# A change to a kernel

A Trainium2 kernel in Tile for eight cores. Each change is traced through the code before it is run; then its result is given, and at the end why.

## The inputs

From the reference program:

~~~python
D_MODEL = 1024
BATCH = 1
SEQ = 1024
DEPTH = 2
GROUP_WIDTH = D_MODEL // 2
D_MIX = 3 * GROUP_WIDTH
BLOCK = 128
RMS_EPS = 1e-6
NEG_INF = -1e30
MLA_HEADS = 8
MLA_NOPE_DIM = 64
MLA_ROPE_DIM = 32
MLA_QK_DIM = MLA_NOPE_DIM + MLA_ROPE_DIM
MLA_V_DIM = 64
MLA_Q_LORA = 256
MLA_KV_LORA = 128
ROPE_THETA = 10000.0
CONV_DIM = GROUP_WIDTH
CONV_WIDTH = 3
SWA_HEADS = 8
SWA_KV_HEADS = 2
SWA_GROUP = SWA_HEADS // SWA_KV_HEADS
SWA_HEAD_DIM = 64
SWA_WINDOW = 128
IN_SPLITS = (
    MLA_Q_LORA, MLA_KV_LORA, MLA_ROPE_DIM, GROUP_WIDTH,
    CONV_DIM, CONV_DIM, CONV_DIM, GROUP_WIDTH,
    SWA_HEADS * SWA_HEAD_DIM, SWA_KV_HEADS * SWA_HEAD_DIM,
    SWA_KV_HEADS * SWA_HEAD_DIM, GROUP_WIDTH,
)
IN_COLS = sum(IN_SPLITS)
kernel_name = "hymba_mla_shortconv_swa_hybrid"
_drawn_inputs = setup_float32
def setup_float32(seed: int = 0) -> dict:
    key = jax.random.key(0)
    ks = jax.random.split(key, 14)
    f32 = jnp.float32
    def nrm(k, shape, scale):
        return jax.random.normal(k, shape, f32) * scale
    def gain(k, n):
        return 1.0 + 0.02 * jax.random.normal(k, (DEPTH, n), f32)
    return {
        "x": jax.random.normal(ks[0], (BATCH, SEQ, D_MODEL), f32),
        "norm_g": gain(ks[1], D_MODEL),
        "w_in": nrm(ks[2], (DEPTH, D_MODEL, IN_COLS), D_MODEL ** -0.5),
        "mla_q_a_norm": gain(ks[3], MLA_Q_LORA),
        "mla_w_qb": nrm(ks[4], (DEPTH, MLA_Q_LORA, MLA_HEADS * MLA_QK_DIM), MLA_Q_LORA ** -0.5),
        "mla_kv_a_norm": gain(ks[5], MLA_KV_LORA),
        "mla_w_kvb": nrm(ks[6], (DEPTH, MLA_KV_LORA, MLA_HEADS * (MLA_NOPE_DIM + MLA_V_DIM)), MLA_KV_LORA ** -0.5),
        "mla_q_norm": gain(ks[7], MLA_QK_DIM),
        "mla_k_norm": gain(ks[8], MLA_QK_DIM),
        "conv_w": nrm(ks[9], (DEPTH, CONV_WIDTH, CONV_DIM), CONV_WIDTH ** -0.5),
        "swa_q_norm": gain(ks[10], SWA_HEAD_DIM),
        "swa_k_norm": gain(ks[11], SWA_HEAD_DIM),
        "swa_sinks": nrm(ks[12], (DEPTH, SWA_HEADS), 0.5),
        "w_out": nrm(ks[13], (DEPTH, D_MIX, D_MODEL), D_MIX ** -0.5),
    }
def setup_float32(seed=0):
    import zlib
    import numpy as np
    out = dict(_drawn_inputs(seed))
    spreads = {}
    factors = {'norm_g': 2.693,
     'mla_q_a_norm': 8.0,
     'mla_kv_a_norm': 8.0,
     'mla_q_norm': 8.0,
     'mla_k_norm': 8.0,
     'swa_q_norm': 8.0,
     'swa_k_norm': 8.0,
     'swa_sinks': 200.0}
    for name, (base, spread) in spreads.items():
        noise = np.random.default_rng([zlib.crc32(name.encode()), seed]).standard_normal(out[name].shape)
        drawn = base * np.exp(spread * noise) if base else spread * noise
        out[name] = __import__('jax').numpy.asarray(drawn.astype(out[name].dtype))
    for name, factor in factors.items():
        out[name] = (out[name] * factor).astype(out[name].dtype)
    return out
def setup_inputs():
    return {k: jnp.asarray(v).astype(jnp.bfloat16) for k, v in setup_float32(0).items()}
~~~

## The kernel

This version passes the check below. Parts that the changes do not touch are left out, as marked.

~~~python
import numpy as np
import ml_dtypes
import concourse.bass as bass
import concourse.tile as tile
from concourse import mybir
from concourse.libnrt import PhysicalAddress, get_dma_mask_from_physical, logical_to_physical_core_id
from concourse.kernels.custom_comms.operand import DstId, remote_transfer
A = mybir.AluOpType
F = mybir.ActivationFunctionType
BF = mybir.dt.bfloat16
H = mybir.dt.float16
F32 = mybir.dt.float32
X = mybir.AxisListType.X
POOL = mybir.EngineType.Pool
GROUPS = [list(range(8))]
EPS = 1e-6
NEG = -1e30
bf16 = ml_dtypes.bfloat16
def input_shard_spec():
    return {"x": (None, ("core_a", "core_b", "hbm"), None)}
def _tables():
    t = {}
# ... lines 23 to 34 left out
    bias = np.zeros((4, 128, 4, 256), np.float32)
# ... lines 36 to 50 left out
def kernel(tc, ins, outs):
    nc = tc.nc
    T = _tables()
    D = {n: nc.inline_tensor(v, name="tab_" + n) for n, v in T.items()}
    out = outs[0][0]
    x_in = ins["x"][0]
    w_in, w_out = ins["w_in"], ins["w_out"]
    pid = nc.sync.partition_id()
    par = pid % 2
    vpid = nc.vector.partition_id()
    from contextlib import ExitStack
    with ExitStack() as es:
        cp = es.enter_context(tc.sbuf_pool(name="const", bufs=1))
        wp = es.enter_context(tc.sbuf_pool(name="w", bufs=1))
        ap_ = es.enter_context(tc.sbuf_pool(name="act", bufs=1))
        sp = es.enter_context(tc.sbuf_pool(name="small", bufs=2))
        pp = es.enter_context(tc.psum_pool(name="ps", bufs=1))
        nc.scalar.preload_act_table_set("natural_log_exp_and_others")
        def psF(shape, dt=F32):
            return pp.tile(shape, dt, name="psF", tag="F", bufs=8)
        x_bf = ap_.tile([128, 1024], BF, name="x_bf")
        nc.sync.dma_start(out=x_bf[:], in_=x_in)
        gx = cp.tile([128, 2, 1024], BF, name="gx")
        nc.scalar.dma_start(out=gx[:, 0, :], in_=ins["norm_g"][0:1, :].to_broadcast([128, 1024]))
        S_ = K()
        S_.ga = cp.tile([128, 6], BF, name="ga")
        nc.scalar.dma_start(out=S_.ga[:, 0:4], in_=ins["mla_q_a_norm"].rearrange("l (c p) -> p (l c)", p=128))
        nc.scalar.dma_start(out=S_.ga[:, 4:6], in_=ins["mla_kv_a_norm"].rearrange("l p -> p l"))
        c128 = cp.tile([128, 4, 128], BF, name="c128")
        nc.scalar.dma_start(out=c128[:].rearrange("p a b -> p (a b)"), in_=D["c128"][:, :])
        ident, blk, maskq, maskt = (c128[:, i, :] for i in range(4))
        ident16 = cp.tile([128, 128], H, name="ident16")
        nc.vector.tensor_copy(out=ident16[:], in_=ident)
        epst = cp.tile([128, 1], F32, name="epst")
        nc.vector.memset(epst[:], EPS)
        onec = cp.tile([128, 1], BF, name="onec")
        nc.vector.memset(onec[:], 1.0)
        rope = cp.tile([128, 65], F32, name="rope")
        flag = rope[:, 64:65]
        bias = [cp.tile([128, 4, 256], BF, name=f"bias{b}") for b in range(2)]
        W = [K(), K()]
        prev_dma = []
        def wload(out, in_, eng=None):
            d = (eng or nc.sync).dma_start(out=out, in_=in_)
            if len(prev_dma) >= 4:
                tc.add_manual_dep(d.ins, prev_dma[-4].ins.name,
                                  mybir.DependencyInfo(mybir.DependencyClass.Sync, mybir.DependencyReason.DATA),
                                  reason="pace")
            prev_dma.append(d)
            return d
        def load_weights(l, part):
            w = W[l]
            win = w_in[l].rearrange("(k p) n -> p k n", p=128)
            if part == 0:
                w.lat = wp.tile([128, 8, 416], BF, name=f"wlat{l}")
                w.qb = wp.tile([128, 2, 768], BF, name=f"wqb{l}")
                w.kvb = wp.tile([128, 1024], BF, name=f"wkvb{l}")
# ... lines 108 to 111 left out
            elif part == 1:
                w.sq = wp.tile([128, 8, 256], BF, name=f"wsq{l}", tag="wsq")
                w.skv = wp.tile([128, 8, 2, 64], BF, name=f"wskv{l}", tag="wskv")
                w.sg = wp.tile([128, 8, 256], BF, name=f"wsg{l}", tag="wsg")
                w.c = wp.tile([128, 8, 4, 256], BF, name=f"wc{l}", tag="wc")
                w.gm = wp.tile([128, 8, 512], BF, name=f"wgm{l}", tag="wgm", bufs=1)
                def half(dst, col):
                    for i in range(2):
                        wload(dst[:, 4 * i:4 * i + 4], win[:, 4 * i:4 * i + 4, bass.ds(col + par * 256, 256)])
                def ld_gm():
                    for i in range(4):
                        wload(w.gm[:, 2 * i:2 * i + 2], win[:, 2 * i:2 * i + 2, 416:928])
# ... lines 124 to 140 left out
            else:
                w.o = wp.tile([128, 8, 1024], BF, name=f"wo{l}", tag="wo", bufs=2)
# ... lines 143 to 149 left out
        def small_dmas():
            e = nc.sync
            S_.gq = cp.tile([128, 2, 32], BF, name="gq")
            S_.gk = cp.tile([128, 2, 32], BF, name="gk")
            S_.gc = cp.tile([64, 2, 2], BF, name="gc")
            S_.cw = cp.tile([128, 2, 2, 3], BF, name="cw")
            S_.gs = cp.tile([128, 2, 2], BF, name="gs")
            S_.sink = cp.tile([128, 2, 4], BF, name="sink")
# ... lines 158 to 176 left out
        def prep_lat():
            gaf = cp.tile([128, 2, 3], F32, name="gaf")
            nc.vector.tensor_copy(out=gaf[:, :, 0:2], in_=S_.ga[:, 0:4].rearrange("p (l c) -> p l c", l=2))
            nc.vector.tensor_copy(out=gaf[:, :, 2], in_=S_.ga[:, 4:6])
            for l in range(2):
                W[l].glf = gaf[:, l, :]
        def prep_small():
            sc = float(96 ** -0.5)
            g = nc.gpsimd
            cc, ss_ = rope[:, 0:32], rope[:, 32:64]
            gqf = cp.tile([128, 2, 32], F32, name="gqf")
            g.tensor_scalar(out=gqf[:], in0=S_.gq[:], scalar1=sc, scalar2=None, op0=A.mult)
            T4 = cp.tile([128, 2, 4, 32], F32, name="T4")
            for l in range(2):
                for i, src in ((0, gqf), (2, S_.gk)):
                    g.tensor_tensor(out=T4[:, l, i, :], in0=src[:, l, :], in1=cc, op=A.mult)
                    g.tensor_tensor(out=T4[:, l, i + 1, 0:16], in0=src[:, l, 16:32], in1=ss_[:, 0:16], op=A.mult)
                    g.tensor_tensor(out=T4[:, l, i + 1, 16:32], in0=src[:, l, 0:16], in1=ss_[:, 16:32], op=A.mult)
            for l in range(2):
                W[l].t1, W[l].t2, W[l].k1, W[l].k2 = (T4[:, l, i, :] for i in range(4))
        def prep_small2():
            sc = float(96 ** -0.5)
            g = nc.gpsimd
            gcol = cp.tile([96, 2], F32, name="gcol")
            g.memset(gcol[64:96, :], 1.0)
            gcf = cp.tile([64, 2], F32, name="gcf")
            g.tensor_scalar(out=gcf[:], in0=S_.gc[:, :, 0], scalar1=sc, scalar2=None, op0=A.mult)
            g.tensor_tensor(out=gcol[0:64, :], in0=gcf[:], in1=S_.gc[:, :, 1], op=A.mult)
            gsw = cp.tile([128, 2], F32, name="gsw_")
            g.tensor_scalar(out=gsw[:], in0=S_.gs[:, :, 0], scalar1=0.125, scalar2=None, op0=A.mult)
            gsw2 = cp.tile([128, 2], F32, name="gsw2")
            g.tensor_tensor(out=gsw2[:], in0=gsw[:], in1=S_.gs[:, :, 1], op=A.mult)
            nsink = cp.tile([128, 2, 4], F32, name="nsink")
# ... lines 210 to 213 left out
            cwf = cp.tile([128, 2, 2, 3], F32, name="cwf")
# ... lines 215 to 221 left out
        def prep_diag(l):
            w = W[l]
            w.dg = cp.tile([128, 2, 3, 128], H, name=f"dg{l}")
            for m in range(2):
                for j in range(3):
                    nc.gpsimd.tensor_scalar(out=w.dg[:, m, j, :], in0=ident16[:], scalar1=w.cwf[:, m, j:j + 1],
                                            scalar2=None, op0=A.mult)
        def load_bias():
            bidx = (7 - pid) // 6
            nc.sync.dma_start(out=bias[1][:].rearrange("p a b -> p (a b)"), in_=D["bias"][bass.ds(par * 128, 128), :])
            nc.sync.dma_start(out=bias[0][:].rearrange("p a b -> p (a b)"),
                              in_=D["bias"][bass.ds((bidx * 2 + par) * 128, 128), :])
# ... lines 234 to 241 left out
        def rsqrt(out_, in_, scale, bias_ap):
            t = sp.tile(list(in_.shape), F32, name="rs_t", tag=f"rs{in_.shape[-1]}")
            nc.scalar.activation(out=t[:], in_=in_, func=F.Ln, bias=bias_ap, scale=scale)
            nc.scalar.activation(out=out_, in_=t[:], func=F.Exp, scale=-0.5)
        def arms():
            for arm in tc.SwitchCoreId([POOL], n=512):
                me = arm.logical % 8
                base = arm.logical - me
                def target(r, arm=arm, base=base):
                    pd = logical_to_physical_core_id(base + r, arm.node_id_4, trn_type="TRN2")
                    return PhysicalAddress.from_phys(pd), get_dma_mask_from_physical(arm.pa.phys, pd)
                yield me, target, arm
        def low8(mask):
            bits = [b for b in range(16) if mask >> b & 1]
            assert len(bits) >= 8
            return sum(1 << b for b in bits[:8])
        def pair_send(name, dst, dst_slot, src_of):
            with tc.collective(replica_groups=GROUPS, shared_outs=[dst[:]], sems=1, stream="pair",
                               alternate_barrier_sems=True) as cc:
                for me, target, arm in arms():
# ... lines 262 to 268 left out
                    cc.remote_dma_fused(tr)
                cc.wait_inc(cc.sems[0], 16, acquire=[dst[:]], expected_ns=2500)
        def one_send(dst, src, to, stream, wide=False):
            with tc.collective(replica_groups=GROUPS, shared_outs=[dst[:]], sems=1, stream=stream,
                               alternate_barrier_sems=True) as cc:
                for me, target, arm in arms():
                    pa, mask = target(to(me))
                    assert not wide or mask.bit_count() == 16
                    cc.remote_dma_fused([remote_transfer(
                        dst_ids=[DstId(rid=pa.rid, pnc=pa.pnc)], dma_engine_mask=mask if wide else low8(mask),
                        remote_sem=cc.sems[0].sem, src=src[:], dst=dst[:])])
                cc.wait_inc(cc.sems[0], 16 if wide else 8, acquire=[dst[:]], expected_ns=2500)
        def chip(dst, src, **pat):
            with tc.collective(replica_groups=GROUPS, shared_outs=[dst[:]], sems=1, stream="chip",
                               alternate_barrier_sems=True) as cc:
                n = cc.remote_dma_broadcast_einops(dst[:], src[:], remote_sem=cc.sems[0], **pat)
                cc.wait_inc(cc.sems[0], n, acquire=[dst[:]])
        qkv_s = ap_.tile([128, 8, 258], H, name="qkv_s")
        nc.vector.memset(qkv_s[:, :, 256:258], 1.0)
        kTm = ap_.tile([128, 1024], H, name="kTm")
        nc.vector.memset(kTm[96:97, :], 1.0)
        tpar = nc.tensor.partition_id() % 2
        E_ = mybir.EngineType
        es.enter_context(tc.manual_schedule(engines={E_.PE, E_.Activation, E_.DVE, E_.Pool}))
        def gate_a(ps, shape):
            xc = ap_.tile(shape, H, name="gxc", tag="gxc", bufs=3)
            nc.vector.tensor_scalar(out=xc[:], in0=ps, scalar1=-40.0, scalar2=None, op0=A.max)
            return xc
        def gate_b(xc, shape):
            t = ap_.tile(shape, F32, name="gt", tag="gt", bufs=1)
            nc.scalar.activation(out=t[:], in_=xc[:], func=F.Exp, scale=-1.0)
            nc.scalar.activation(out=t[:], in_=t[:], func=F.Ln, bias=1.0)
            s = ap_.tile(shape, H, name="gs16", tag="gs16", bufs=2)
            nc.scalar.activation(out=s[:], in_=t[:], func=F.Exp, scale=-1.0)
            return s
        def gate_c(xc, s, shape, name):
            g = ap_.tile(shape, H, name=name, tag=name)
            nc.vector.tensor_tensor(out=g[:], in0=xc[:], in1=s[:], op=A.mult)
            return g
        warm = cp.tile([128, 512], H, name="warm")
        nc.vector.memset(warm[:], 0.0)
        def heat(n):
            pw = psF([128, 512])
            for _ in range(n):
                nc.tensor.matmul(pw[:], lhsT=warm[:, 0:128], rhs=warm[:], start=True, stop=True)
        heat(8)
        x_cur = x_bf
        for l in range(2):
            w = W[l]
            ss = sp.tile([128, 3], F32, name="ss")
            if l == 0:
                xgf = ap_.tile([128, 1024], F32, name="xgf", tag="xgf")
            for i, (a, b) in enumerate(((0, 512), (512, 768), (768, 1024))):
                junk = ap_.tile([128, 512], BF, name="junk", tag="junk")
                nc.scalar.activation(out=junk[:, 0:b - a], in_=x_cur[:, a:b], func=F.Square, accum_out=ss[:, i:i + 1])
            for n in range(2):
                sl = slice(n * 512, (n + 1) * 512)
                nc.vector.tensor_tensor(out=xgf[:, sl], in0=x_cur[:, sl], in1=gx[:, l, sl], op=A.mult)
            sst = sp.tile([128, 1], F32, name="sst")
            nc.vector.tensor_reduce(out=sst[:], in_=ss[:], axis=X, op=A.add)
            r = sp.tile([128, 1], F32, name="r")
            rsqrt(r[:], sst[:], 1.0 / 1024, epst[:])
            hr = [ap_.tile([128, 512], H, name=f"hr{n}", tag=f"hr{n}") for n in range(2)]
            nc.vector.tensor_scalar(out=hr[0][:], in0=xgf[:, 0:512], scalar1=r[:], scalar2=None, op0=A.mult)
            nc.scalar.activation(out=hr[1][:], in_=xgf[:, 512:1024], func=F.Copy, scale=r[:])
            hown = ap_.tile([128, 8, 128], H, name="hown", tag="hown")
            for n in range(2):
# ... lines 336 to 338 left out
                if n == 0:
                    nc.vector.tensor_copy(out=hown[:, 0:4], in_=pt[:])
                else:
                    nc.scalar.copy(out=hown[:, 4:8], in_=pt[:])
            h2 = ap_.tile([128, 2, 8, 128], H, name="h2", tag="h2")
            pair_send("h", h2, lambda s: h2[:, s], lambda d: hown[:])
            if l == 0:
                prep_lat()
                prep_small()
            else:
                xg = wp.tile([128, 8, 2, 512], BF, name="xg", tag="wo", bufs=2)
            pl = psF([128, 3, 128])
            pm = psF([128, 64])
            def pl_mm(m):
                for k in range(8):
                    nc.tensor.matmul(pl[:, m, :], lhsT=w.lat[:, k, m * 128:(m + 1) * 128], rhs=hown[:, k, :],
                                     start=(k == 0), stop=(k == 7))
# ... lines 356 to 360 left out
            lsq = ap_.tile([128, 3, 128], BF, name="lsq", tag="lsq")
            nc.scalar.activation(out=lsq[:], in_=pl[:], func=F.Square)
            lat = ap_.tile([128, 3, 128], H, name="lat", tag="lat")
            for m in (2, 0, 1):
                nc.vector.tensor_scalar(out=lat[:, m, :], in0=pl[:, m, :], scalar1=w.glf[:, m:m + 1], scalar2=None,
                                        op0=A.mult)
            def gm_mm(a, b):
                for k in range(a, b):
                    nc.tensor.matmul(pg[:], lhsT=hown[:, k, :], rhs=w.gm[:, k, :], start=(k == 0), stop=(k == 7))
            if l == 1:
                pg = psF([128, 512])
                gm_mm(0, 3)
            else:
                heat(2)
            nc.tensor.matmul(pm[:, 33:34], lhsT=lsq[:, 2, :], rhs=onec[:], start=True, stop=True)
# ... lines 376 to 392 left out
            mkr = sp.tile([128, 34], F32, name="mkr")
            nc.vector.tensor_copy(out=mkr[:], in_=pm[:, 0:34])
            eq = sp.tile([128, 1], F32, name="eq")
            nc.vector.tensor_scalar(out=eq[:], in0=mkr[:, 32:33], scalar1=EPS / 256, scalar2=EPS * EPS, op0=A.mult,
                                    op1=A.add)
            rkv = sp.tile([128, 1], F32, name="rkv")
            rsqrt(rkv[:], mkr[:, 33:34], 1.0 / 128, epst[:])
            kr2 = sp.tile([128, 32], F32, name="kr2")
            skr = sp.tile([128, 1], F32, name="skr")
            nc.scalar.activation(out=kr2[:], in_=mkr[:, 0:32], func=F.Square, accum_out=skr[:])
            sqk = ap_.tile([128, 8, 64], F32, name="sqk", tag="sqk")
            for n in range(2):
                nc.scalar.activation(out=sqk[:, 4 * n:4 * n + 4], in_=pkvs[n][:, :, 0:64], func=F.Square, scale=rkv[:])
            sqq = ap_.tile([128, 8, 96], F32, name="sqq", tag="sqq")
# ... lines 407 to 411 left out
            kt = sp.tile([128, 32], F32, name="kt")
            ku = sp.tile([128, 32], F32, name="ku")
# ... lines 414 to 417 left out
            ek = sp.tile([128, 1], F32, name="ek")
            nc.vector.tensor_scalar(out=ek[:], in0=skr[:], scalar1=1.0 / 96, scalar2=EPS, op0=A.mult, op1=A.add)
            q1 = ap_.tile([128, 8, 32], F32, name="q1", tag="q1")
            q2 = ap_.tile([128, 8, 32], F32, name="q2", tag="q2")
            st = sp.tile([128, 16], F32, name="st")
            def qrope(n):
                hs = slice(4 * n, 4 * n + 4)
                nc.vector.tensor_tensor(out=q1[:, hs], in0=pqs[n][:, :, 64:96],
                                        in1=w.t1.unsqueeze(1).to_broadcast([128, 4, 32]), op=A.mult)
                nc.vector.tensor_tensor(out=q2[:, hs, 0:16], in0=pqs[n][:, :, 80:96],
                                        in1=w.t2[:, 0:16].unsqueeze(1).to_broadcast([128, 4, 16]), op=A.mult)
                nc.vector.tensor_tensor(out=q2[:, hs, 16:32], in0=pqs[n][:, :, 64:80],
                                        in1=w.t2[:, 16:32].unsqueeze(1).to_broadcast([128, 4, 16]), op=A.mult)
            qrope(0)
            nc.vector.tensor_reduce(out=st[:, 8:16], in_=sqk[:], axis=X, op=A.add)
            rk = sp.tile([128, 8], F32, name="rk")
# ... lines 434 to 436 left out
            rq = sp.tile([128, 8], F32, name="rq")
            rsqrt(rq[:], st[:, 0:8], 1.0 / 96, eq[:])
            rkk = sp.tile([128, 8], F32, name="rkk")
# ... lines 440 to 444 left out
            nc.vector.tensor_tensor(out=qkv_s[:, :, 160:192], in0=kt[:].unsqueeze(1).to_broadcast([128, 8, 32]),
                                    in1=rk[:].unsqueeze(2).to_broadcast([128, 8, 32]), op=A.mult)
            nc.vector.tensor_tensor(out=q1[:], in0=q1[:], in1=q2[:], op=A.add)
            for n in range(2):
                hs = slice(4 * n, 4 * n + 4)
                nc.vector.tensor_tensor(out=qkv_s[:, hs, 0:64], in0=pqs[n][:, :, 0:64],
                                        in1=rq[:, hs].unsqueeze(2).to_broadcast([128, 4, 64]), op=A.mult)
            nc.vector.tensor_tensor(out=qkv_s[:, :, 64:96], in0=q1[:],
                                    in1=rq[:].unsqueeze(2).to_broadcast([128, 8, 32]), op=A.mult)
            qkv = ap_.tile([128, 8, 258], H, name="qkv", tag="qkv")
            chip(qkv, qkv_s, rearrange="R p S f -> S p R f")
            def proj_mm(pc, wt, ms=(0, 1)):
                for m in ms:
                    for k in range(8):
                        nc.tensor.matmul(pc[:, m], lhsT=wt[:, k, m * 128:(m + 1) * 128], rhs=h2[:, :, k, :],
                                         start=(k == 0), stop=(k == 7))
            def ptile():
                return psF([128, 2, 2, 128])
            def fl(pc):
                return pc[:].rearrange("p m b c -> p m (b c)")
            yoc = ap_.tile([128, 2, 2, 128], BF, name="yoc", tag="yoc")
            yos = ap_.tile([128, 2, 2, 128], H, name="yos", tag="yos")
            SW = {}
            def swa1(b):
                nms = sp.tile([128, 4], F32, name="nms")
                pss = [psF([128, 2, 256]) for i in range(2)]
                for i in range(2):
                    nc.tensor.matmul(pss[i][:], lhsT=ident, rhs=bias[b][:, 2 * i:2 * i + 2, :], start=True, stop=False)
                for m in range(2):
                    for i in range(2):
                        lo = 64 * i
                        nc.tensor.matmul(pss[i][:, m, :], lhsT=qT2[lo:lo + 64, m, b, :],
                                         rhs=kT[lo:lo + 64, b * 128:b * 128 + 256], start=False, stop=(m == 1))
                for i in range(2):
                    ps = pss[i]
                    nc.vector.tensor_reduce(out=nms[:, 2 * i:2 * i + 2], in_=ps[:], axis=X, op=A.max, negate=True)
                nc.vector.tensor_tensor(out=nms[:], in0=nms[:], in1=w.nsink, op=A.min)
                tmp = sp.tile([128, 4], F32, name="tmps")
                nc.vector.tensor_tensor(out=tmp[:], in0=nms[:], in1=w.nsink, op=A.subtract)
                SW[b] = (pss, nms, tmp)
            def swaexp(b):
                pss, nms, tmp = SW[b]
                ls = sp.tile([128, 4], F32, name="ls")
                p = ap_.tile([128, 4, 256], H, name="pswa", tag="pswa")
                for hh in range(4):
                    nc.scalar.activation(out=p[:, hh, :], in_=pss[hh // 2][:, hh % 2, :], func=F.Exp,
                                         bias=nms[:, hh:hh + 1], accum_out=ls[:, hh:hh + 1])
                es_ = sp.tile([128, 4], F32, name="es_")
                nc.scalar.activation(out=es_[:], in_=tmp[:], func=F.Exp)
                SW[b] = (p, ls, es_)
            def swa1b(b):
                p, ls, es_ = SW[b]
                nc.vector.tensor_tensor(out=ls[:], in0=ls[:], in1=es_[:], op=A.add)
                rls = sp.tile([128, 4], F32, name="rls")
                nc.vector.reciprocal(out=rls[:], in_=ls[:])
                dl = ap_.tile([128, 4, 128], H, name="dl", tag="dl")
                for s in range(4):
                    nc.vector.tensor_scalar(out=dl[:, s, :], in0=ident16[:], scalar1=rls[:, s:s + 1], scalar2=None,
                                            op0=A.mult)
                SW[b] = (p, dl)
            def swa2(b):
                p, dl = SW[b]
                pTs_ = ap_.tile([128, 8, 128], H, name="pTs_", tag="pTs_")
                for g in range(2):
                    pt = psF([128, 4, 128])
                    for i in range(4 * g, 4 * g + 4):
                        nc.tensor.matmul(pt[:, i % 4, :], lhsT=p[:, i // 2, (i % 2) * 128:(i % 2) * 128 + 128],
                                         rhs=dl[:, i // 2, :], start=True, stop=True)
                    if g == 0:
                        nc.vector.tensor_copy(out=pTs_[:, 0:4], in_=pt[:])
                    else:
                        nc.scalar.copy(out=pTs_[:, 4:8], in_=pt[:])
                SW[b] = pTs_
            def swa3(b):
                pTs_ = SW[b]
                po = psF([128, 2, 128])
                for hi in range(2):
                    for m in range(2):
                        for kb in range(2):
                            nc.tensor.matmul(po[64 * hi:64 * hi + 64, m, :], lhsT=vS[:, b + kb, :],
                                             rhs=pTs_[:, 2 * (2 * hi + m) + kb, :], start=(kb == 0), stop=(kb == 1))
                SW[b] = po
            def swa4(b):
                po = SW[b]
                nc.vector.tensor_tensor(out=yos[:, b], in0=po[:], in1=gsw[:, :, b * 128:(b + 1) * 128],
                                        op=A.mult)
# ... lines 531 to 536 left out
            ssk = ap_.tile([64, 256], BF, name="ssk", tag="ssk")
# ... lines 538 to 544 left out
            ha = ap_.tile([128, 196], H, name="ha", tag="ha")
            vS = ap_.tile([128, 3, 64], H, name="vS", tag="vS")
            nc.scalar.copy(out=vS[:, 1:3, :], in_=pv[:])
            nc.scalar.copy(out=ha[:, 128:192], in_=pv[:, 1, :])
            rsk = ap_.tile([64, 256], F32, name="rsk", tag="rsk")
            rsqrt(rsk[:], pk[0:64, 256:512], 1.0, epst[0:64, :])
            kT = ap_.tile([128, 384], H, name="kT", tag="kT")
# ... lines 552 to 557 left out
            ssq = ap_.tile([128, 2, 256], BF, name="ssq", tag="ssq")
            nc.scalar.activation(out=ssq[:], in_=fl(psq), func=F.Square)
            U = ap_.tile([128, 2, 260], H, name="U", tag="U")
# ... lines 561 to 564 left out
            rsq_ = ap_.tile([128, 2, 256], F32, name="rsq_", tag="rsq_")
            rsqrt(rsq_[:].rearrange("p a b -> p (a b)"), pmq[:].rearrange("p a b -> p (a b)"), 1.0, epst[:])
            qT2 = ap_.tile([128, 2, 2, 128], H, name="qT2", tag="qT2")
            nc.vector.scalar_tensor_tensor(out=qT2[:].rearrange("p a b c -> p a (b c)"), in0=fl(psq), scalar=w.gsw,
                                           in1=rsq_[:], op0=A.mult, op1=A.mult)
            csb = ap_.tile([128, 2, 256], H, name="csb", tag="csb")
            nc.scalar.copy(out=csb[:], in_=fl(pc2))
            qT = ap_.tile([128, 1024], H, name="qT", tag="qT")
            ptq = psF([128, 1024], H)
            ptk = psF([128, 1024], H)
            def tr(dst, c0, b0):
                for b in range(b0, b0 + 4):
                    nc.tensor.transpose(dst[0:96, b * 128:(b + 1) * 128], qkv[:, b, c0:c0 + 96], ident16[:])
            def ev(dst, src, hf, g):
                cs = slice(hf * 512, (hf + 1) * 512)
                if g == "q":
                    nc.vector.tensor_scalar(out=dst[0:96, cs], in0=src[0:96, cs], scalar1=w.gcol, scalar2=None,
                                            op0=A.mult)
                elif hf:
                    nc.vector.tensor_copy(out=dst[0:96, cs], in_=src[0:96, cs])
                else:
                    nc.scalar.copy(out=dst[0:96, cs], in_=src[0:96, cs])
            tr(ptk, 96, 0)
            tr(ptk, 96, 4)
            tr(ptq, 0, 4)
            tr(ptq, 0, 0)
            ev(kTm, ptk, 0, "k")
            ev(kTm, ptk, 1, "k")
            ev(qT, ptq, 1, "q")
            ev(qT, ptq, 0, "q")
            pc0 = ptile()
            proj_mm(pc0, w.c[:, :, 0, :])
            nc.vector.tensor_tensor(out=U[:, :, 2:258], in0=fl(pc0), in1=csb[:], op=A.mult)
            nc.vector.tensor_copy(out=ha[:, 192:196].rearrange("p (a b) -> p a b", a=2), in_=U[:, :, 256:258])
            hl = ap_.tile([128, 196], H, name="hl", tag="hl")
            one_send(hl, ha, lambda me: (me + 2) % 8, "pair")
            prep_diag(l)
            if l == 1:
                nc.gpsimd.memset(xg[:], 0.0)
                gmx = gate_a(pg[:], [128, 512])
            o_s = ap_.tile([128, 8, 64], H, name="o_s", tag="o_s")
            nms_ = {}
            def smax(t):
                two = t >= 2
                nm = sp.tile([128, 2], H, name="nm", bufs=4)
                nm2 = sp.tile([128, 2, 2], F32, name="nm2") if two else None
                nms_[t] = nm
                for i in range(2):
                    qb = 2 * t + i
                    d0 = qb * 128
                    for kh in range(1 + two):
                        a = kh * 512
                        n = min(d0 + 128, a + 512) - a
                        ps = psF([128, 512])
                        if d0 > a:
                            e = min(d0 - a, 512)
                            nc.tensor.matmul(ps[:, 0:e], lhsT=qT[0:96, d0:d0 + 128], rhs=kTm[0:96, a:a + e],
                                             start=True, stop=True)
                        if d0 - a < 512:
                            nc.tensor.matmul(ps[:, d0 - a:n], lhsT=ident, rhs=maskq, start=True, stop=False)
                            nc.tensor.matmul(ps[:, d0 - a:n], lhsT=qT[0:96, d0:d0 + 128], rhs=kTm[0:96, d0:d0 + 128],
                                             start=False, stop=True)
                        dst = nm2[:, kh, i:i + 1] if two else nm[:, i:i + 1]
                        nc.vector.tensor_reduce(out=dst, in_=ps[:, 0:n], axis=X, op=A.max, negate=True)
                if two:
                    nc.vector.tensor_tensor(out=nm[:], in0=nm2[:, 0, :], in1=nm2[:, 1, :], op=A.min)
            def aug(t):
                pn = psF([128, 512])
                for i in range(2):
                    nc.tensor.matmul(pn[0:1, i * 128:(i + 1) * 128], lhsT=nms_[t][:, i:i + 1], rhs=ident16[:],
                                     start=True, stop=True)
                nc.scalar.copy(out=qT[96:97, t * 256:(t + 1) * 256], in_=pn[0:1, 0:256])
            pTs = {}
            def sexp(t):
                for jp in range(t + 1):
                    ps = psF([128, 512])
                    last = jp == t
                    for u in range(2):
                        j = 2 * jp + u
                        kk_ = kTm[0:97, j * 128:(j + 1) * 128]
                        if not last:
                            nc.tensor.matmul(ps[:, u * 256:u * 256 + 256], lhsT=kk_, rhs=qT[0:97, t * 256:t * 256 + 256],
                                             start=True, stop=True)
                        else:
                            q0 = j * 128
                            nc.tensor.matmul(ps[:, u * 256:u * 256 + 128], lhsT=ident, rhs=maskt, start=True,
                                             stop=False)
                            nc.tensor.matmul(ps[:, u * 256:u * 256 + 128], lhsT=kk_, rhs=qT[0:97, q0:q0 + 128],
                                             start=False, stop=True)
                            if u == 0:
                                nc.tensor.matmul(ps[:, 128:256], lhsT=kk_, rhs=qT[0:97, q0 + 128:q0 + 256],
                                                 start=True, stop=True)
                    n = 384 if last else 512
                    pT = ap_.tile([128, 512], H, name="pT", tag="pT", bufs=8)
                    nc.scalar.activation(out=pT[:, 0:n], in_=ps[:, 0:n], func=F.Exp)
                    pTs[t, jp] = pT
            def pv_mm(t):
                po = psF([128, 2, 66])
                for i in range(2):
                    qb = 2 * t + i
                    for j in range(qb + 1):
                        c0 = 256 if j == 2 * t + 1 else (j % 2) * 256 + i * 128
                        nc.tensor.matmul(po[:, i, :], lhsT=pTs[t, j // 2][:, c0:c0 + 128], rhs=qkv[:, j, 192:258],
                                         start=(j == 0), stop=(j == qb))
                rl = sp.tile([128, 2, 1], F32, name="rl")
                nc.vector.reciprocal(out=rl[:], in_=po[:, :, 64:65])
                nc.vector.tensor_tensor(out=o_s[:, 2 * t:2 * t + 2, :], in0=po[:, :, 0:64],
                                        in1=rl[:].to_broadcast([128, 2, 64]), op=A.mult)
            psg = ptile()
            pc3 = ptile()
            smax(3)
            swa1(1)
            smax(2)
            aug(3)
            proj_mm(pc3, w.c[:, :, 3, :], (0,))
            sexp(3)
            smax(1)
            aug(2)
            proj_mm(pc3, w.c[:, :, 3, :], (1,))
            swaexp(1)
            sexp(2)
            swa1b(1)
            cgx = gate_a(fl(pc3), [128, 2, 256])
            smax(0)
            aug(1)
            proj_mm(psg, w.sg, (0,))
            pv_mm(3)
            sexp(1)
            swa2(1)
            aug(0)
            proj_mm(psg, w.sg, (1,))
            pv_mm(2)
            sexp(0)
            cgs = gate_b(cgx, [128, 2, 256])
            if l == 1:
                gms = gate_b(gmx, [128, 512])
                gm = gate_c(gmx, gms, [128, 512], "gm")
            nc.vector.tensor_copy(out=kT[:, 0:128], in_=hl[:, 0:128])
            nc.vector.tensor_copy(out=vS[:, 0, :], in_=hl[:, 128:192])
            nc.vector.tensor_scalar(out=U[:, :, 0:2], in0=hl[:, 192:196].rearrange("p (a b) -> p a b", a=2),
                                    scalar1=flag, scalar2=None, op0=A.mult)
            swa1(0)
            pv_mm(1)
            swa3(1)
            sgx = gate_a(fl(psg), [128, 2, 256])
            pv_mm(0)
            o_r = ap_.tile([128, 8, 64], H, name="o_r", tag="o_r")
            chip(o_r, o_s, rearrange="R p S f -> S p R f")
            swaexp(0)
            pc1 = ptile()
            proj_mm(pc1, w.c[:, :, 1, :])
            sgc = gate_c(cgx, cgs, [128, 2, 256], "sgc")
            swa1b(0)
            sgs = gate_b(sgx, [128, 2, 256])
            gb = ap_.tile([128, 2, 256], H, name="gb", tag="gb")
            nc.vector.tensor_tensor(out=gb[:], in0=fl(pc1), in1=sgc[:], op=A.mult)
# ... lines 721 to 725 left out
            if l == 0:
                pg = psF([128, 512])
                gm_mm(0, 8)
                gmx = gate_a(pg[:], [128, 512])
            swa2(0)
            for m in range(2):
                nc.vector.tensor_tensor(out=yoc[:, :, m, :], in0=py[:, m, :].rearrange("p (b c) -> p b c", b=2),
                                        in1=gb[:, m, :].rearrange("p (b c) -> p b c", b=2), op=A.mult)
            gsw = gate_c(sgx, sgs, [128, 2, 256], "gswa")
            swa4(1)
            if l == 0:
                gms = gate_b(gmx, [128, 512])
                gm = gate_c(gmx, gms, [128, 512], "gm")
            swa3(0)
            swa4(0)
            ym = ap_.tile([128, 512], H, name="ym", tag="ym")
            nc.vector.tensor_tensor(out=ym[:], in0=o_r[:].rearrange("p a b -> p (a b)"), in1=gm[:], op=A.mult)
            prt = ap_.tile([128, 1024], H, name="prt", tag="prt")
            oth = ap_.tile([128, 1024], H, name="oth", tag="oth")
            pps = [psF([128, 512]) for n in range(2)]
            def g_mm(ps, who, n, cs):
                sl = slice(n * 512, (n + 1) * 512)
                for c in cs:
                    nc.tensor.matmul(ps[n][:], lhsT=(yoc, yos)[c // 2][:, bass.ds(who, 1), c % 2, :].rearrange("p a b -> p (a b)"),
                                     rhs=w.o[:, c, sl], start=(c == 0), stop=(c == 3))
            for cs in ((0, 1), (2, 3)):
                for n in range(2):
                    g_mm(pps, 1 - tpar, n, cs)
            for n in range(2):
                sl = slice(n * 512, (n + 1) * 512)
                nc.scalar.copy(out=oth[:, sl], in_=pps[n][:])
            one_send(prt, oth, lambda me: me ^ 1, "pair", wide=True)
            pt = psF([128, 4, 128], H)
            for i in range(4):
                nc.tensor.transpose(pt[:, i, :], ym[:, i * 128:(i + 1) * 128], ident16[:])
            ymT = ap_.tile([128, 4, 128], H, name="ymT", tag="ymT")
            nc.vector.tensor_copy(out=ymT[:], in_=pt[:])
            xr = ap_.tile([128, 1024], F32, name="xr", tag="xr")
            for n in range(2):
                sl = slice(n * 512, (n + 1) * 512)
                nc.vector.tensor_tensor(out=xr[:, sl], in0=x_cur[:, sl], in1=prt[:, sl], op=A.add)
            x_new = ap_.tile([128, 1024], F32 if l == 0 else BF, name=f"x_new{l}", tag="x_new")
            if l == 0:
                xgf = ap_.tile([128, 1024], F32, name="xgf", tag="xgf")
            for (a, b) in ((0, 512), (512, 768), (768, 1024)):
                po_ = psF([128, 512])
                for c in range(8):
                    lhs = ((yoc, yos)[c // 2][:, bass.ds(tpar, 1), c % 2, :].rearrange("p a b -> p (a b)") if c < 4
                           else ymT[:, c - 4, :])
                    nc.tensor.matmul(po_[:, 0:b - a], lhsT=lhs, rhs=w.o[:, c, a:b], start=(c == 0), stop=(c == 7))
                nc.vector.tensor_tensor(out=x_new[:, a:b], in0=po_[:, 0:b - a], in1=xr[:, a:b], op=A.add)
            if l == 1:
                for n in range(2):
                    with tc.collective(replica_groups=GROUPS, shared_outs=[xg[:, :, n, :]], sems=1, stream=f"fin{n}",
                                       alternate_barrier_sems=True) as cc:
                        sl = slice(n * 512, (n + 1) * 512)
                        for me, target, arm in arms():
                            pa, mask = target(0)
                            cc.remote_dma_fused([remote_transfer(
                                dst_ids=[DstId(rid=pa.rid, pnc=pa.pnc)], dma_engine_mask=mask,
                                remote_sem=cc.sems[0].sem, src=x_new[:, sl], dst=xg[:, me, n, :])])
                            if me == 0:
                                tot = 0
                                for r2 in range(8):
                                    ps_ = logical_to_physical_core_id(arm.logical + r2, arm.node_id_4, trn_type="TRN2")
                                    tot += get_dma_mask_from_physical(ps_, arm.pa.phys).bit_count()
                                cc.wait_inc(cc.sems[0], tot, acquire=[xg[:, :, n, :]])
                for n in range(2):
                    sl = slice(n * 512, (n + 1) * 512)
                    nc.sync.dma_start(out=out[:, sl].rearrange("(r p) d -> p r d", p=128), in_=xg[:, :, n, :])
            x_cur = x_new
~~~

## The check

Each version is built for the chip and then run in the instruction-level simulator with its race detector on. The run must end, and the outputs must be finite and agree with the reference within bounds. A version can fail by a data race, a semaphore race, a deadlock, NaN or inf, wrong values, a read of memory that it has not written, or a refusal by the build. The simulator fills memory that was never written with NaN and refuses most reads of bytes that still belong to an earlier tile. Tile gives a tile its slot at its first write; tiles of one tag take their slots in the order in which the code first writes them, while other ready work may be reordered; a deadlock over slots is found when the kernel is built.

## Change 1, to the kernel above

~~~diff
--- before.py
+++ after.py
@@ -79,6 +79,9 @@
         c128 = cp.tile([128, 4, 128], BF, name="c128")
         nc.scalar.dma_start(out=c128[:].rearrange("p a b -> p (a b)"), in_=D["c128"][:, :])
         ident, blk, maskq, maskt = (c128[:, i, :] for i in range(4))
+        maskw = cp.tile([128, 512], BF, name="maskw")
+        nc.vector.memset(maskw[:, 0:384], 0.0)
+        nc.vector.tensor_copy(out=maskw[:, 384:512], in_=maskq)
         ident16 = cp.tile([128, 128], H, name="ident16")
         nc.vector.tensor_copy(out=ident16[:], in_=ident)
         epst = cp.tile([128, 1], F32, name="epst")
@@ -346,7 +349,7 @@
                 prep_lat()
                 prep_small()
             else:
-                xg = wp.tile([128, 8, 2, 512], BF, name="xg", tag="wo", bufs=2)
+                xg = wp.tile([128, 8, 1024], BF, name="xg", tag="wo", bufs=2)
             pl = psF([128, 3, 128])
             pm = psF([128, 64])
             def pl_mm(m):
@@ -468,26 +471,25 @@
             def swa1(b):
                 nms = sp.tile([128, 4], F32, name="nms")
                 pss = [psF([128, 2, 256]) for i in range(2)]
-                for i in range(2):
-                    nc.tensor.matmul(pss[i][:], lhsT=ident, rhs=bias[b][:, 2 * i:2 * i + 2, :], start=True, stop=False)
                 for m in range(2):
                     for i in range(2):
                         lo = 64 * i
                         nc.tensor.matmul(pss[i][:, m, :], lhsT=qT2[lo:lo + 64, m, b, :],
-                                         rhs=kT[lo:lo + 64, b * 128:b * 128 + 256], start=False, stop=(m == 1))
-                for i in range(2):
-                    ps = pss[i]
-                    nc.vector.tensor_reduce(out=nms[:, 2 * i:2 * i + 2], in_=ps[:], axis=X, op=A.max, negate=True)
-                nc.vector.tensor_tensor(out=nms[:], in0=nms[:], in1=w.nsink, op=A.min)
+                                         rhs=kT[lo:lo + 64, b * 128:b * 128 + 256], start=True, stop=True)
+                sb = ap_.tile([128, 4, 256], F32, name="sb", tag="sb")
+                for hh in (0, 2, 1, 3):
+                    nc.vector.tensor_tensor_reduce(out=sb[:, hh, :], in0=pss[hh // 2][:, hh % 2, :],
+                                                   in1=bias[b][:, hh, :], scale=-1.0, scalar=w.nsink[:, hh:hh + 1],
+                                                   op0=A.add, op1=A.min, accum_out=nms[:, hh:hh + 1])
                 tmp = sp.tile([128, 4], F32, name="tmps")
                 nc.vector.tensor_tensor(out=tmp[:], in0=nms[:], in1=w.nsink, op=A.subtract)
-                SW[b] = (pss, nms, tmp)
+                SW[b] = (sb, nms, tmp)
             def swaexp(b):
-                pss, nms, tmp = SW[b]
+                sb, nms, tmp = SW[b]
                 ls = sp.tile([128, 4], F32, name="ls")
                 p = ap_.tile([128, 4, 256], H, name="pswa", tag="pswa")
                 for hh in range(4):
-                    nc.scalar.activation(out=p[:, hh, :], in_=pss[hh // 2][:, hh % 2, :], func=F.Exp,
+                    nc.scalar.activation(out=p[:, hh, :], in_=sb[:, hh, :], func=F.Exp, scale=-1.0,
                                          bias=nms[:, hh:hh + 1], accum_out=ls[:, hh:hh + 1])
                 es_ = sp.tile([128, 4], F32, name="es_")
                 nc.scalar.activation(out=es_[:], in_=tmp[:], func=F.Exp)
@@ -600,15 +602,13 @@
             one_send(hl, ha, lambda me: (me + 2) % 8, "pair")
             prep_diag(l)
             if l == 1:
-                nc.gpsimd.memset(xg[:], 0.0)
                 gmx = gate_a(pg[:], [128, 512])
             o_s = ap_.tile([128, 8, 64], H, name="o_s", tag="o_s")
             nms_ = {}
             def smax(t):
                 two = t >= 2
-                nm = sp.tile([128, 2], H, name="nm", bufs=4)
-                nm2 = sp.tile([128, 2, 2], F32, name="nm2") if two else None
-                nms_[t] = nm
+                nm = sp.tile([128, 2], F32, name="nm", bufs=4)
+                nm2 = sp.tile([128, 2], F32, name="nm2") if two else None
                 for i in range(2):
                     qb = 2 * t + i
                     d0 = qb * 128
@@ -616,18 +616,18 @@
                         a = kh * 512
                         n = min(d0 + 128, a + 512) - a
                         ps = psF([128, 512])
-                        if d0 > a:
-                            e = min(d0 - a, 512)
-                            nc.tensor.matmul(ps[:, 0:e], lhsT=qT[0:96, d0:d0 + 128], rhs=kTm[0:96, a:a + e],
-                                             start=True, stop=True)
-                        if d0 - a < 512:
-                            nc.tensor.matmul(ps[:, d0 - a:n], lhsT=ident, rhs=maskq, start=True, stop=False)
-                            nc.tensor.matmul(ps[:, d0 - a:n], lhsT=qT[0:96, d0:d0 + 128], rhs=kTm[0:96, d0:d0 + 128],
-                                             start=False, stop=True)
-                        dst = nm2[:, kh, i:i + 1] if two else nm[:, i:i + 1]
-                        nc.vector.tensor_reduce(out=dst, in_=ps[:, 0:n], axis=X, op=A.max, negate=True)
-                if two:
-                    nc.vector.tensor_tensor(out=nm[:], in0=nm2[:, 0, :], in1=nm2[:, 1, :], op=A.min)
+                        nc.tensor.matmul(ps[:, 0:n], lhsT=qT[0:96, d0:d0 + 128], rhs=kTm[0:96, a:a + n],
+                                         start=True, stop=True)
+                        if kh < two:
+                            nc.vector.tensor_reduce(out=nm2[:, i:i + 1], in_=ps[:, 0:n], axis=X, op=A.max, negate=True)
+                        else:
+                            sj = ap_.tile([128, 512], BF, name="sj", tag="sj")
+                            nc.vector.tensor_tensor_reduce(
+                                out=sj[:, 0:n], in0=ps[:, 0:n], in1=maskw[:, 512 - n:512], scale=-1.0,
+                                scalar=nm2[:, i:i + 1] if two else 3e38, op0=A.add, op1=A.min, accum_out=nm[:, i:i + 1])
+                nmh = sp.tile([128, 2], H, name="nmh", bufs=4)
+                nc.vector.tensor_copy(out=nmh[:], in_=nm[:])
+                nms_[t] = nmh
             def aug(t):
                 pn = psF([128, 512])
                 for i in range(2):
@@ -647,16 +647,16 @@
                                              start=True, stop=True)
                         else:
                             q0 = j * 128
-                            nc.tensor.matmul(ps[:, u * 256:u * 256 + 128], lhsT=ident, rhs=maskt, start=True,
-                                             stop=False)
-                            nc.tensor.matmul(ps[:, u * 256:u * 256 + 128], lhsT=kk_, rhs=qT[0:97, q0:q0 + 128],
-                                             start=False, stop=True)
-                            if u == 0:
-                                nc.tensor.matmul(ps[:, 128:256], lhsT=kk_, rhs=qT[0:97, q0 + 128:q0 + 256],
-                                                 start=True, stop=True)
+                            nq = 256 - 128 * u
+                            nc.tensor.matmul(ps[:, u * 256:u * 256 + nq], lhsT=kk_, rhs=qT[0:97, q0:q0 + nq],
+                                             start=True, stop=True)
                     n = 384 if last else 512
                     pT = ap_.tile([128, 512], H, name="pT", tag="pT", bufs=8)
                     nc.scalar.activation(out=pT[:, 0:n], in_=ps[:, 0:n], func=F.Exp)
+                    if last:
+                        dv = pT[:].rearrange("p (a b) -> p a b", a=2)[:, :, 0:128]
+                        nc.gpsimd.affine_select(out=dv, in_=dv, pattern=[[0, 2], [1, 128]], compare_op=A.is_ge,
+                                                fill=0.0, base=0, channel_multiplier=-1)
                     pTs[t, jp] = pT
             def pv_mm(t):
                 po = psF([128, 2, 66])
@@ -691,30 +691,27 @@
             pv_mm(3)
             sexp(1)
             swa2(1)
-            aug(0)
-            proj_mm(psg, w.sg, (1,))
-            pv_mm(2)
-            sexp(0)
-            cgs = gate_b(cgx, [128, 2, 256])
-            if l == 1:
-                gms = gate_b(gmx, [128, 512])
-                gm = gate_c(gmx, gms, [128, 512], "gm")
             nc.vector.tensor_copy(out=kT[:, 0:128], in_=hl[:, 0:128])
             nc.vector.tensor_copy(out=vS[:, 0, :], in_=hl[:, 128:192])
             nc.vector.tensor_scalar(out=U[:, :, 0:2], in0=hl[:, 192:196].rearrange("p (a b) -> p a b", a=2),
                                     scalar1=flag, scalar2=None, op0=A.mult)
             swa1(0)
+            aug(0)
+            proj_mm(psg, w.sg, (1,))
+            pv_mm(2)
+            sexp(0)
+            swaexp(0)
+            cgs = gate_b(cgx, [128, 2, 256])
             pv_mm(1)
             swa3(1)
             sgx = gate_a(fl(psg), [128, 2, 256])
             pv_mm(0)
             o_r = ap_.tile([128, 8, 64], H, name="o_r", tag="o_r")
             chip(o_r, o_s, rearrange="R p S f -> S p R f")
-            swaexp(0)
+            swa1b(0)
             pc1 = ptile()
             proj_mm(pc1, w.c[:, :, 1, :])
             sgc = gate_c(cgx, cgs, [128, 2, 256], "sgc")
-            swa1b(0)
             sgs = gate_b(sgx, [128, 2, 256])
             gb = ap_.tile([128, 2, 256], H, name="gb", tag="gb")
             nc.vector.tensor_tensor(out=gb[:], in0=fl(pc1), in1=sgc[:], op=A.mult)
@@ -733,11 +730,10 @@
                                         in1=gb[:, m, :].rearrange("p (b c) -> p b c", b=2), op=A.mult)
             gsw = gate_c(sgx, sgs, [128, 2, 256], "gswa")
             swa4(1)
-            if l == 0:
-                gms = gate_b(gmx, [128, 512])
-                gm = gate_c(gmx, gms, [128, 512], "gm")
             swa3(0)
             swa4(0)
+            gms = gate_b(gmx, [128, 512])
+            gm = gate_c(gmx, gms, [128, 512], "gm")
             ym = ap_.tile([128, 512], H, name="ym", tag="ym")
             nc.vector.tensor_tensor(out=ym[:], in0=o_r[:].rearrange("p a b -> p (a b)"), in1=gm[:], op=A.mult)
             prt = ap_.tile([128, 1024], H, name="prt", tag="prt")
@@ -767,7 +763,7 @@
             x_new = ap_.tile([128, 1024], F32 if l == 0 else BF, name=f"x_new{l}", tag="x_new")
             if l == 0:
                 xgf = ap_.tile([128, 1024], F32, name="xgf", tag="xgf")
-            for (a, b) in ((0, 512), (512, 768), (768, 1024)):
+            for (a, b) in ((0, 512), (512, 768), (768, 1024)) if l == 0 else ((0, 256), (256, 640), (640, 1024)):
                 po_ = psF([128, 512])
                 for c in range(8):
                     lhs = ((yoc, yos)[c // 2][:, bass.ds(tpar, 1), c % 2, :].rearrange("p a b -> p (a b)") if c < 4
@@ -775,22 +771,22 @@
                     nc.tensor.matmul(po_[:, 0:b - a], lhsT=lhs, rhs=w.o[:, c, a:b], start=(c == 0), stop=(c == 7))
                 nc.vector.tensor_tensor(out=x_new[:, a:b], in0=po_[:, 0:b - a], in1=xr[:, a:b], op=A.add)
             if l == 1:
-                for n in range(2):
-                    with tc.collective(replica_groups=GROUPS, shared_outs=[xg[:, :, n, :]], sems=1, stream=f"fin{n}",
-                                       alternate_barrier_sems=True) as cc:
-                        sl = slice(n * 512, (n + 1) * 512)
+                cuts = ((0, 256), (256, 640), (640, 1024))
+                with tc.collective(replica_groups=GROUPS, shared_outs=[xg[:]], sems=3, stream="fin",
+                                   alternate_barrier_sems=True) as cc:
+                    for n, (a, b) in enumerate(cuts):
                         for me, target, arm in arms():
                             pa, mask = target(0)
                             cc.remote_dma_fused([remote_transfer(
                                 dst_ids=[DstId(rid=pa.rid, pnc=pa.pnc)], dma_engine_mask=mask,
-                                remote_sem=cc.sems[0].sem, src=x_new[:, sl], dst=xg[:, me, n, :])])
+                                remote_sem=cc.sems[n].sem, src=x_new[:, a:b], dst=xg[:, me, a:b])])
                             if me == 0:
                                 tot = 0
                                 for r2 in range(8):
                                     ps_ = logical_to_physical_core_id(arm.logical + r2, arm.node_id_4, trn_type="TRN2")
                                     tot += get_dma_mask_from_physical(ps_, arm.pa.phys).bit_count()
-                                cc.wait_inc(cc.sems[0], tot, acquire=[xg[:, :, n, :]])
-                for n in range(2):
-                    sl = slice(n * 512, (n + 1) * 512)
-                    nc.sync.dma_start(out=out[:, sl].rearrange("(r p) d -> p r d", p=128), in_=xg[:, :, n, :])
+                                cc.wait_inc(cc.sems[n], tot, acquire=[xg[:, :, a:b]])
+                with tc.If(pid == 0):
+                    for a, b in cuts:
+                        nc.sync.dma_start(out=out[:, a:b].rearrange("(r p) d -> p r d", p=128), in_=xg[:, :, a:b])
             x_cur = x_new
~~~

### Trace

1. The hunks, in order.
 - Constants: new `maskw` [128,512] BF, zero in 0:384 and `maskq` in 384:512.
 - `xg`: shape [128,8,1024], same tag "wo", same bytes.
 - `swa1`/`swaexp`: bias matmuls dropped, `tensor_tensor_reduce` into new `sb` [128,4,256] F32, exp with `scale=-1.0`.
 - `memset(xg)` removed.
 - `smax`: one matmul per half, mask through `maskw`, scratch `sj`, `nm` now F32, new `nmh`.
 - `sexp`: `maskt` matmul removed, Pool `affine_select` on `pT` after the exp.
 - Order: `swa1(0)`, `swaexp(0)` and `swa1b(0)` earlier; the `gm` gate later.
 - End: other column cuts, one collective with three semaphores, output under `tc.If(pid == 0)`.

2. `maskw`: does every byte have a writer before the first read? The memset writes 0:384 and `tensor_copy(out=maskw[:, 384:512], in_=maskq)` writes the rest; `maskq` comes from the `c128` DMA, a dependency Tile tracks. Contents of the table are in omitted lines. All 512 columns are covered.

3. `swa1`: is the algebra the same? With (in0 + in1)·scale, `sb` = -(s + bias), and a min started at `w.nsink[:, hh:hh+1]` gives min(-max, nsink), the old `nms`. The exp is exp(-sb + nms) = exp(s + bias - max). Index hh = 2i+m selects `pss[hh // 2][:, hh % 2]`, and the old bias slice 2i:2i+2 has the same order. A masked column has about 1e30 in `sb`, so its exponent is about -1e30 and it becomes 0. The mask here is still applied before the exp.

4. PSUM in `swa1`: each m now uses `start=True`. Does m=1 harm m=0 in one 2 KiB bank? On the Trainium skill's PSUM page `first_mm` clears bits and not data, and the m=0 half takes no more accumulation. Rows lo=0 write only `pss[0]` and rows lo=64 only `pss[1]`, so two row tiles do not meet in one bank. The vector instruction has one PSUM input and one SBUF input, which that page allows. Closed by `pss[i][:, m, :]`.

5. `smax`, t=0, i=0: d0=0, n=128; `kh < two` is 0 < False, so the else branch reads `maskw[:, 384:512]`. t=1, i=1: d0=384, n=512, the whole `maskw`. t=3, i=1: d0=896; kh=0 has n=512 and writes `nm2[:, 1:2]`; kh=1 has a=512, n=512, and starts its min from that column. The diagonal block always falls in the last 128 columns. `nmh` rounds to H as the former `nm` did, and `aug` reads `nms_[t]`, now `nmh`. The maximum taken is therefore over permitted keys only, which matters for the next step.

6. `sexp`, last pair: u=0 has nq=256 and writes ps 0:256; u=1 has nq=128 and writes 256:384; `n = 384`, so the exp reads written columns only. The select covers columns 0:128 and 256:384 through `dv`, keeping q - k ≥ 0, which is causal for keys on partitions. `pv_mm` uses c0 = 0, 128 and 256 for these blocks, so placement agrees. Pool touches SBUF only.

7. Can the exp in that tile overflow before the select acts? The lines are `nc.scalar.activation(out=pT[:, 0:n], in_=ps[:, 0:n], func=F.Exp)` and only then `affine_select`. The ps value is s(q,k) - max over permitted keys, because row 96 of `qT` has the negated maximum. For a future key nothing bounds that difference by 0. The old `maskt` matmul bounded it.

8. Size of the difference. The inputs multiply `mla_q_norm` and `mla_k_norm` by 8. In the kernel the nope part takes sc times both gains through `gcol`, and the rope part takes `gqf` on q and `S_.gk` on k, with sc = 96^-0.5. Normalized q and k have squared length near 96, so a dot product of nearly independent vectors has spread near sqrt(96). The score spread is about 64 · sqrt(96) / sqrt(96) = 64.

9. Trip t=0, u=0, query 0: the only permitted key is 0, so the reference is s(0,0). There are 127 future keys in the block, whose largest score is expected some 2.5 spreads up, about 160. An exponent above about 11 exceeds fp16's 65504, and one above about 88 exceeds fp32. The same holds for early queries of every diagonal block, with eight blocks per core, eight cores and two layers. Some infinite exp results in `pT` (dtype H) are all but certain. The select would later replace those entries with 0.0, so the final output need not show them, but inf is written on the way.

10. Moved SWA work: does `swa1(0)` read halo data early? The three copies from `hl` move ahead of it and carry the receive dependency. `swa1(1)` reads `kT[..., 128:384]`, disjoint from the 0:128 just written. `ha` is sent before any core waits in this order, so no cross-core cycle appears.

11. Slots: `pss` now frees inside `swa1` rather than at `swaexp`, so the eight "F" banks carry less. For gates, layer 1 holds `gmx`, `cgx` and `sgx`, three against `bufs=3`. In "gs16", `cgs` ends at `sgc` before `sgs` begins, and `sgs` and `gms` make at most two. No slot cycle follows.

12. Final collective: cuts 0:256, 256:640 and 640:1024 cover 1024 columns and match the layer-1 loop. Each semaphore is separate, and each transfer names `cc.sems[n]`. Core 0 sends its own piece n before waiting for piece n; the others do not wait for core 0's later pieces. On core 0 every `xg` row `me` is written before the read. Other cores leave `xg` unread under `tc.If(pid == 0)`, so removal of the memset leaves no unwritten read. Whether their output is examined is not in the code; formerly it held zeros.

13. Weighing: new operands, indices, slots and semaphores close on printed lines. The exp of unmasked diagonal scores in step 9 happens on every schedule, already in layer 0 at `sexp(3)`, before any output. The forecast is that inf on the way stops this version, the remaining doubt being that the select cleans the values before use.

Verdict before the run: it produces NaN or inf (chance of passing: 11 in 100).

### Result

The version produced NaN or inf.

~~~text
concourse.bass_interp.WorkerFailure: Worker process crashed during simulation: 1 (exit code 1), 4 (exit code 1), 5 (exit code 1), 7 (exit code 1), 8 (exit code 1)
Worker 1 raised bass_rust.NonfiniteError: dt.float32@psF_1750_set:[[512, 128], [1, 384]]_acted has 1 nonfinite elements, 0.002034505208333333%
(The other workers' errors are in this exception's `raised`, and on stderr.)
~~~

## Trying a fix

Steps 7 to 9 found it: worker 1 has one nonfinite float32 element in the activation result of `psF_1750`, whose 384 columns are the `n = 384` of a last pair. Future-key scores need a bound before the exp; a vector min supplies it without restoring the mask matmul.

~~~diff
--- before.py
+++ after.py
@@ -653,4 +653,7 @@
                     n = 384 if last else 512
                     pT = ap_.tile([128, 512], H, name="pT", tag="pT", bufs=8)
+                    if last:
+                        dp = ps[:].rearrange("p (a b) -> p a b", a=2)[:, :, 0:128]
+                        nc.vector.tensor_scalar(out=dp, in0=dp, scalar1=8.0, scalar2=None, op0=A.min)
                     nc.scalar.activation(out=pT[:, 0:n], in_=ps[:, 0:n], func=F.Exp)
                     if last:
~~~

With the bound, a diagonal exp is at most about 2981, finite in fp16, and `affine_select` then zeroes the future keys. A permitted score exceeds its maximum only by rounding, well under 8, so it is unchanged. The in-place float32 PSUM write takes no slot and follows the matmuls in code order. What remains is a fault hidden behind this one, in the select, the three-semaphore collective or the unwritten output of other cores; a pass is more likely. Chance of passing: 77 in 100.

The patched version passed the check.

The run confirms that bounding the diagonal scores at 8.0 before the exp removes the inf; the patched version was not run on a chip. It cures the overflow itself and keeps the merged matmuls and the select. By the printed lines the select would discard the inf anyway, so the bound removes an intermediate inf that this check refuses and changes no value that `pv_mm` reads. It gives up a direct path from the score matmul to the exp: in each last pair the exp now waits for one more vector instruction. That permitted scores stay under the bound rests partly on the left-out mask table.

## Why change 1 failed

The rule comes from the message together with the printed order of the exp and the select: the simulator rejects a nonfinite activation result even if a later instruction would discard it. Before the change, `lhsT=ident, rhs=maskt, start=True` entered the mask into PSUM ahead of the scores, likely about -1e30 for future keys (the table is left out), so their exp was 0.

On a chip only the checker objects: by the printed lines `affine_select` would put 0.0 over every future-key entry of `pT` before `pv_mm` reads it (not run).

The trace in hindsight. The forecast was right. Steps 7 and 8 hold and decided it, with step 9's sizing of query 0.

Step 10 is false in "`ha` is sent before any core waits": `tr` reads the received `qkv`, and `proj_mm` the received `h2`, before `one_send(hl, ha, ...)`. True is that nothing reads `hl` earlier.

Step 12's order of send and wait holds, but no core waits at `cc.wait_inc` itself: it only declares a count, and the later output DMA waits.

Step 13's "already in layer 0 at `sexp(3)`" is a guess. Step 9 sized query 0, which belongs to `sexp(0)`; in `sexp(3)` queries start at 768 and have at least 769 permitted keys. The message names neither layer nor call. For the same reason step 9 is false in "The same holds for early queries of every diagonal block": only early queries of the first block have few permitted keys, so in later blocks such a gap is possible but rarer.

The doubt whether the later select saves the run is settled: it does not. The patched version keeps that select and passes, so the select was not itself a fault, and neither the final collective nor the output that other cores leave unwritten stopped the check. Step 3's 1e30 and step 5's maximum over permitted keys rested on the left-out tables; step 2's coverage did not.

To carry over. When a causal mask moves from before an exp to after it, check that the subtracted maximum, or some other bound, still covers every column the exp reads; a maximum over permitted keys alone can let masked scores overflow, and this simulator rejects that inf even when a select would remove it.
